# A change to a kernel

A Trainium2 kernel in raw Bass. Each change is traced through the code before it is run; then its result is given, and at the end why.

## The inputs

From the reference program:

~~~python
D_MODEL = 2048
BATCH = 1
SEQ = 256
DEPTH = 1
MIX_WIDTH = D_MODEL
DIFF_WIDTH = MIX_WIDTH // 2
MLA_WIDTH = MIX_WIDTH - DIFF_WIDTH
DH_DIFF = 64
DV_DIFF = 2 * DH_DIFF
H_DIFF = DIFF_WIDTH // DV_DIFF
QK_NOPE = 128
QK_ROPE = 64
QK_HEAD = QK_NOPE + QK_ROPE
V_MLA = 128
H_MLA = MLA_WIDTH // V_MLA
Q_LORA = 512
KV_LORA = 256
ROPE_THETA = 10000.0
D_FF = ((8 * D_MODEL + 3 * 256 - 1) // (3 * 256)) * 256
REL_BUCKETS = 32
REL_MAX_DIST = 128
Q_BLOCK = 128
EPS = 1e-6
Q_DIFF_COLS = H_DIFF * 2 * DH_DIFF
K_DIFF_COLS = H_DIFF * 2 * DH_DIFF
V_DIFF_COLS = H_DIFF * DV_DIFF
IN_COLS = Q_DIFF_COLS + K_DIFF_COLS + V_DIFF_COLS + Q_LORA + KV_LORA + QK_ROPE
N_MEM = 256
BRANCH_W = 1024
N_BRANCH = 3
CHUNK = 128
SG_GROUPS = 8
SG_GROUP_W = BRANCH_W // SG_GROUPS
SSM_GROUP_W = 16
SSM_GROUPS = BRANCH_W // SSM_GROUP_W
SSM_STATE = 64
XA_HEADS = 4
XA_HEAD_DIM = BRANCH_W // XA_HEADS
N_IN = 7 * BRANCH_W + N_BRANCH * D_MODEL
DT_MIN = 1e-3
DT_MAX = 1e-1
EIG_CLIP = 1e-4
def setup_inputs(seed=0):
    out = dict(first_inputs(seed))
    for name, value in second_inputs(seed + 1).items():
        if name != "x":
            out[name + "_2"] = value
    return out
def setup_inputs(seed=0):
    import zlib
    import numpy as np
    out = dict(_drawn_inputs(seed))
    spreads = {}
    factors = {'g_norm1': 8.0,
     'g_q_diff': 8.0,
     'g_k_diff': 8.0,
     'lambda_vecs': 8.0,
     'g_subln': 23.774,
     'g_q_a': 8.0,
     'g_kv_a': 8.0,
     'g_q_mla': 8.0,
     'g_k_mla': 8.0,
     'g_norm2': 7.068,
     'mem_norm_g_2': 41.711,
     'sg_ln_g_2': 42.456,
     'sg_ln_b_2': 64.0,
     'ssm_a_re_2': 64.0,
     'ssm_a_im_2': 26.352,
     'ssm_log_dt_2': 27.616,
     'ssm_b_re_2': 35.032,
     'ssm_b_im_2': 37.008,
     'ssm_c_re_2': 36.416,
     'ssm_c_im_2': 37.72,
     'glu_w_2': 27.0,
     'glu_b_2': 64.0,
     'pre_norm_g_2': 4.963,
     'post_norm_g_2': 8.0,
     'sg_w_2': 2.723,
     'sg_b_2': 8.0,
     'ssm_d_2': 8.0}
    for name, (base, spread) in spreads.items():
        noise = np.random.default_rng([zlib.crc32(name.encode()), seed]).standard_normal(out[name].shape)
        drawn = base * np.exp(spread * noise) if base else spread * noise
        out[name] = __import__('jax').numpy.asarray(drawn.astype(out[name].dtype))
    for name, factor in factors.items():
        out[name] = (out[name] * factor).astype(out[name].dtype)
    return out
~~~

## The kernel

This version passes the check below. Parts that the changes do not touch are left out, as marked.

~~~python
from contextlib import ExitStack, contextmanager
import numpy as np
import concourse.bass as bass
from concourse import mybir
F32 = mybir.dt.float32
F32R = mybir.dt.float32r
ALU = mybir.AluOpType
ACT = mybir.ActivationFunctionType
AXX = mybir.AxisListType.X
P = 128
SEQ = 256
TT = SEQ // P
D = 2048
KD = D // P
W = 512
# ... lines 16 to 19 left out
BW = 1024
IN2 = 7 * BW + 3 * D
SLOTS = 4
# ... lines 23 to 30 left out
ROWS = {}
# ... lines 32 to 38 left out
WIDE_ROWS = {"c": "c", "g_norm1": "g_norm1", "g_norm2": "g_norm2", "mem_g": "mem_norm_g_2", "pre_g": "pre_norm_g_2"}
ROW_DMAS = len(ROWS) - len(WIDE_ROWS) + 2
SMALL_DMAS = 8
S0 = "gggg"
S1 = "gagagaga"
A8 = "aaaaaaaa"
G8 = "gggggggg"
# ... lines 46 to 51 left out
PARTS6 = ["gb"] * 6 + ["g"] * 2
QUARTERS = 4
TAU = 64
# ... lines 55 to 60 stand in the diff
          "a0", "a1", "a2", "a3", "read2", "x0", "x1", "x2", "x3", "read3", "y00", "y01", "y10", "y11", "b0", "b1", "b2", "b3",
          "m0", "m1", "m2", "m3", "m4", "m5", "m6", "m7"])
TILE = {name: k for k, name in enumerate(TILES)}
LINKS = {('act', 'diff'): 2, ('dve', 'diff'): 8, ('dve', 'mla'): 4, ('pool', 'diff'): 2}
class Place:
    SERIES = ("raw", "ring", "fold", "unit", "block", "chunk", "ada", "head", "norm", "tanh", "high", "link")
    def __init__(self, engine, name, link):
        self.engine, self.name, self.sem = engine, name, link
# ... lines 69 to 75 left out
    def slot(self, series, slots):
        assert self.i is None or self.per.get(series, 0) % slots == 0
        return self.n[series] % slots
    def behind(self, start, u):
        return start + u - self.n["unit"]
    def landed(self):
        v = 16 * (self.n["raw"] // SLOTS + 1)
        return v if self.i is None else self.i * (16 * self.per["raw"] // SLOTS) + v
# ... lines 84 to 88 left out
    def loop(self, key, count, **per):
        if self.sem is not None:
            per["link"] = LINKS.get((self.name, key), 0)
        before = dict(self.n)
# ... lines 93 to 96 left out
        for s in self.SERIES:
            if s == "link" and self.n[s] - before[s] != per.get(s, 0):
                raise AssertionError(("LINK", self.name, key, self.n[s] - before[s]))
            assert self.n[s] - before[s] == per.get(s, 0), (self.name, key, s, self.n[s] - before[s])
            self.n[s] = before[s] + count * per.get(s, 0)
def build(nc, t, out):
    ctx = ExitStack()
    with ctx:
        def sb(name, shape, dt=F32, stack=ctx):
            return stack.enter_context(nc.sbuf_tensor(name, shape, dt))
        def sem(name):
            return ctx.enter_context(nc.semaphore(name))
        raw = sb("raw", [P, SLOTS, 2, W])
        w_hi = sb("w_hi", [P, SLOTS, 2, W], F32R)
        w_lo = sb("w_lo", [P, SLOTS, 2, W], F32R)
# ... lines 112 to 139 left out
        part_sums = sb("part_sums", [P, TT, 4])
# ... lines 141 to 146 left out
        with ExitStack() as ph:
            x_tok = sb("x_tok", [P, TT, D], stack=ph)
            m_tok = sb("m_tok", [P, TT, D], stack=ph)
            ring = sb("ring", [P, RING, AW], stack=ph)
            k_tok = sb("k_tok", [P, TT, BW], stack=ph)
# ... lines 152 to 176 left out
            lg = sb("lg", [P, 2, 2, W], stack=ph)
            bias_t = sb("bias_t", [P, HD, TT, SEQ], stack=ph)
        scaled_mla = lg[:, :, 1, 0:2 * P].rearrange("p s (a n) -> p s a n", a=TT)
# ... lines 180 to 188 stand in the diff
            y_x = y_ax[:, 2048:4096].rearrange("p (a n) -> p a n", a=TT)
            x1_back = y_ax[:, :].rearrange("p (a n) -> p a n", a=TT)
            uT = sb("uT", [P, 8, SEQ], stack=ph)
# ... lines 192 to 200 left out
            with ExitStack() as q:
                prep = sb("prep", [P, 8 * BW], stack=q)
# ... lines 203 to 213 left out
            with ExitStack() as q:
                m_hi = sb("m_hi", [P, KD, SEQ], F32R, stack=q)
            st = sb("st", [P, 2 * D], stack=ph)
# ... lines 217 to 227 stand in the diff
        psum = ctx.enter_context(nc.psum_tensor("psum", [P, 8, W], F32))
        line_dram = nc.dram_tensor("rel_line", (HD, P, W), F32, kind="Internal").ap()
        x1_dram = nc.dram_tensor("x1_kept", (P, TT * D), F32, kind="Internal").ap()
        landed = [sem(f"landed{i}") for i in range(SLOTS)]
        ring_landed = [sem(f"ring_landed{i}") for i in range(RING)]
        ring_used = sem("ring_used")
        raw_used, hi_ready, units_multiplied = sem("raw_used"), sem("hi_ready"), sem("units_multiplied")
# ... lines 235 to 243 left out
        rows_in, mem_in, x_in, small_in, gate_b_in = (sem(n) for n in ("rows_in", "mem_in", "x_in", "small_in", "gate_b_in"))
        consts_set, c_tanh = sem("consts_set"), sem("c_tanh")
        mem_scaled, x_scaled, comb_set = sem("mem_scaled"), sem("x_scaled"), sem("comb_set")
        line_summed, line_set, line_out, bias_in = (sem(n) for n in ("line_summed", "line_set", "line_out", "bias_in"))
# ... lines 248 to 252 left out
        head_out, head_scaled, head_oT, head_high, head_done = (sem("head_" + n) for n in ("out", "scaled", "oT", "high", "done"))
        latent_copied, latent_squared, pe_ready = sem("latent_copied"), sem("latent_squared"), sem("pe_ready")
        x1_in, x1_set, xn_set, x1_out, x1_block, x1_squared = (sem(n) for n in ("x1_in", "x1_set", "xn_set", "x1_out", "x1_block", "x1_squared"))
        hidden_set = sem("hidden_set")
        ssm_in, sgw_in, sgw_masked, parts_set, ln_in, side_in, pe_in = (
            sem(n) for n in ("ssm_in", "sgw_in", "sgw_masked", "parts_set", "ln_in", "side_in", "pe_in"))
# ... lines 259 to 265 left out
        merged_set, post_in, x1_back_in, out_squared, out_set, stored = (
            sem(n) for n in ("merged_set", "post_in", "x1_back_in", "out_squared", "out_set", "stored"))
# ... lines 268 to 275 left out
        def _(sp):
# ... lines 277 to 280 left out
            def load(seg, src=None):
                for kind in seg:
# ... lines 283 to 290 left out
                    s = pl.slot("raw", SLOTS)
# ... lines 292 to 304 left out
            load(G8, ["xa_wv", 0, W, W])
# ... lines 306 to 308 left out
            for b in range(3):
                load("gaga" if b < 2 else "gg", ["w_q_b", 0, b * W, W])
# ... lines 311 to 335 left out
            for part in (3, 1, 0, 2, 5, 4, 6):
                for b in range(2):
                    load(S0 + S0, ["w_in_2", 0, part * BW + b * W, W])
            for b in range(4):
                load(S0 + S0, ["w_in_2", 0, 7 * BW + b * W, W])
                load(S0, ["w_branch", 0, b * W, W])
            with pl.loop("branch2", 4, raw=12) as i:
                load(S0 + S0, ["w_in_2", 0, i * W + (7 * BW + 2 * D), W])
# ... lines 344 to 346 left out
            with pl.loop("branch1", 4, raw=12) as i:
                load(S0 + S0, ["w_in_2", 0, i * W + (7 * BW + D), W])
# ... lines 349 to 352 left out
            for a in range(TT):
                for h in range(2):
                    sp.wait_ge(out_set, 2 * a + h + 1)
                    sp.dma_start(tok_view(out)[:, a, h * BW:(h + 1) * BW], out_t[:, a, h * BW:(h + 1) * BW]).then_inc(stored, 16)
            sp.wait_ge(stored, 16 * 2 * TT)
        @block.tensor
        def _(pe):
            pl = Place(pe, "pe", None)
            pe.sem_inc(units_multiplied, SLOTS)
            pe.sem_inc(raw_used, SLOTS)
# ... lines 363 to 369 left out
            def turn(srcs, rows=P):
                bank = 4 + pl.slot("chunk", 2)
                pe.wait_ge(chunks_taken, pl.at("chunk", 1))
                for j, src in enumerate(srcs):
# ... lines 374 to 380 left out
            def operand_ready():
                pe.wait_ge(chunks_taken, pl.at("chunk", 2))
            def banks_free():
                operand_ready()
# ... lines 385 to 387 left out
            def begin(hi, lo, tile, units, width=W):
                state.update(hi=hi, lo=lo, tile=tile, u=0, units=units, width=width)
            def multiply(seg):
                for kind in seg:
                    if kind != "g":
                        pl.step("fold")
                        pl.step("ring" if kind == "b" else "raw")
                        continue
                    pl.step("raw")
                    b, u, units, width = pl.slot("block", 2), state["u"], state["units"], state["width"]
                    if u == 0:
                        pe.wait_ge(pair_taken[b], pl.at("block", 0) // 2 + 1 if pl.i is None else taken_value(b))
                    pe.wait_ge(raw_used, pl.at("raw", SLOTS))
                    s = pl.slot("unit", SLOTS)
                    for a in range(TT):
                        for kk in range(2):
                            k = state["tile"] + 2 * u + kk
                            cut = slice(a * P, (a + 1) * P)
                            for n, (x, w) in enumerate(((state["hi"], w_hi), (state["lo"], w_hi), (state["hi"], w_lo))):
                                last = pe.matmul(pair(b)[:, a, 0:width], x[:, k, cut], w[:, s, kk, 0:width],
                                                 start=(u == 0 and kk == 0 and n == 0),
                                                 stop=(u == units - 1 and kk == 1 and n == 2))
                    last.then_inc(units_multiplied, 1)
                    pl.step("unit")
                    state["u"] += 1
                    if state["u"] == units:
                        pl.step("block")
            def taken_value(b):
                return pl.i * (pl.per["block"] // 2) + (pl.n["block"] // 2 + 1)
            def sum_ada():
# ... lines 418 to 422 left out
                else:
                    pe.wait_ge(raw_used, pl.at("raw", SLOTS))
# ... lines 425 to 434 left out
            def turn_and_multiply(x, kinds, ready=None):
# ... lines 436 to 452 left out
                for u in range(8):
                    pe.wait_ge(chunks_taken, 2 + before + u + 1)
                    multiply(kinds[u] if isinstance(kinds, list) else kinds)
# ... lines 456 to 460 left out
            pe.wait_ge(rows_in, 16 * ROW_DMAS)
# ... lines 462 to 465 left out
            multiply("b" * KD)
# ... lines 467 to 469 left out
            operand_ready()
            for m in range(3):
                begin(x_hi, x_lo, 0, 8)
                multiply(B2)
                sum_ada()
                if m == 1:
# ... lines 476 to 478 left out
                    for j, k in enumerate((18, 8, 13, 20, 21)):
# ... lines 480 to 482 left out
            begin(x_hi, x_lo, 0, 8)
            multiply(G8)
# ... lines 485 to 488 left out
            for b in range(1, 8):
                begin(x_hi, x_lo, 0, 8, W if b < 7 else IN1 - 7 * W)
                multiply(B6)
# ... lines 492 to 496 left out
            def turn_weights(s, wgt, done, h):
                pe.wait_ge(done, h)
# ... lines 499 to 542 left out
            multiply(A8)
# ... lines 544 to 548 left out
            for b in range(3):
                begin(c_hi, c_lo, 0, 2)
                multiply("gaga" if b < 2 else "gg")
            for b in range(4):
                begin(c_hi, c_lo, 4, 1)
                multiply("ga")
            sum_ada()
            banks_free()
            def begin_mla(ahead):
# ... lines 558 to 565 left out
                for s in range(2):
# ... lines 567 to 569 left out
                    for a in range(TT):
                        to = psum[:, 4 * s + 2, a * SEQ:(a + 1) * SEQ]
                        pe.matmul(to, stT[:, s, 0, a * P:(a + 1) * P], stT[:, s, 0, SEQ:2 * SEQ], start=True, stop=False)
                        last = pe.matmul(to, stT[0:64, s, 1, a * P:(a + 1) * P], stT[0:64, s, 1, SEQ:2 * SEQ],
# ... lines 574 to 589 left out
            for b in range(4):
                begin(x_hi, x_lo, 0, 8)
                multiply(D_LATE if b in (0, 2) else D_EVEN)
                if b % 2:
                    sum_ada()
            def turn_hidden(n):
                pe.wait_ge(hidden_set, n)
                turn_all(hid, 4)
            def ffn_body(seg, n=None, last=False):
                begin(x_hi, x_lo, 0, 8)
                multiply(seg)
                multiply(seg)
                if n is not None:
                    turn_hidden(n)
                if last:
                    sum_ada()
                begin(x_hi, x_lo, 0, 8)
                multiply(S0 + S0)
            turn_and_multiply(xn, "ga", lambda u: pe.wait_ge(xn_set, 2 if u < 2 else 4))
            begin(x_hi, x_lo, 0, 8)
            multiply(S0 + S0)
            for b in range(1, 4):
# ... lines 612 to 627 stand in the diff
                if n >= 2:
                    pe.wait_ge(tile_free[n % 2], n // 2)
                return psum[:, 4 + n % 2, :]
            def turned_tile(name, srcs):
                to = tile(name)
                for j, src in enumerate(srcs):
                    last = pe.transpose(to[:, j * P:(j + 1) * P], src, ident[:, :])
# ... lines 635 to 637 left out
            def up_to(u):
                while pl.n["unit"] - first < u:
                    at = pl.n["unit"] - first
                    if at < 0:
                        if (at + DOWN2) % 10 == 0:
                            begin(f_hi, f_lo, 0, 10)
                    elif at >= F_END:
                        if (at - F_END) % 8 == 0:
                            begin(m_hi, m_lo, 0, 8)
                    elif at < XG_END:
                        if at % 8 == 0:
                            begin(x_hi, x_lo, 0, 8)
                    elif BR2_END <= at < GLU_END:
                        if at % 4 == 0:
                            begin(yb_hi, yb_lo, 0, 4)
                    else:
                        c = (at - (XG_END if at < BR2_END else GLU_END)) % 12
                        if c == 0:
                            begin(x_hi, x_lo, 0, 8)
                        elif c == 8:
                            begin(yo_hi, yo_lo, 0, 4)
                    multiply("g")
# ... lines 660 to 670 left out
            def read(k):
                pe.wait_ge(states_set, k + 1)
                to = tile(f"read{k}")
                for f in range(2):
                    for ri in range(2):
                        for q in range(4):
                            rows = slice(32 * q, 32 * q + 32)
                            last = pe.matmul(to[rows, f * SEQ:(f + 1) * SEQ], cT[:, ri, 2 * k + f, rows],
                                             states[:, :, ri, 4 * f + q, :], start=(ri == 0), stop=(ri == 1), skip_group_check=True)
                last.then_inc(tile_full, 1)
            def gate_z(k):
                to = tile(f"z{k}")
                for g in (2 * k, 2 * k + 1):
                    last = pe.matmul(to[:, g % 2 * 256:g % 2 * 256 + 256], sgT[:, g, :], y_x[:, :, g * P:(g + 1) * P],
# ... lines 685 to 689 left out
            def score(h):
                pe.wait_ge(q_turned, h + 1)
                to = tile(f"s{h}")
                for a in range(TT):
                    for j in range(2):
                        last = pe.matmul(to[:, a * SEQ:(a + 1) * SEQ], q_T[:, h % 2, j * SEQ + a * P:j * SEQ + (a + 1) * P],
# ... lines 696 to 700 left out
            def weigh_x(h):
                pe.wait_ge(x_wT_set, h + 1)
                to = tile(f"o{h}")
                for i in range(TT):
                    for kt in range(2):
                        last = pe.matmul(to[:, i * 256:(i + 1) * 256], x_wT[:, h % 2, kt * SEQ + i * P:kt * SEQ + (i + 1) * P],
                                         mem_v[:, kt, h * 256:(h + 1) * 256], start=(kt == 0), stop=(kt == 1))
                last.then_inc(tile_full, 1)
# ... lines 709 to 714 stand in the diff
                    turn_x(2 * b - 2 + j)
            up_to(4)
            turn_x(6)
# ... lines 718 to 722 left out
            operand_ready()
# ... lines 724 to 729 left out
            for at, name, wide in ((20, "B", wide_b), (24, "C", wide_c)):
# ... lines 731 to 735 left out
            for k in range(2):
                turned_tile(f"G{k}", [sgw[:, 4 * k + j, :] for j in range(4)])
# ... lines 738 to 814 left out
            pe.wait_ge(tile_free[0], TILE["x1"] // 2 + 1)
# ... lines 816 to 852 left out
        def _(act):
# ... lines 854 to 861 left out
            def split(seg, width=W):
                for kind in seg:
                    if kind == "g":
                        s, r = pl.slot("unit", SLOTS), pl.slot("raw", SLOTS)
                        act.wait_ge(landed[r], pl.landed())
                        act.wait_ge(units_multiplied, pl.at("unit", 1))
                        act.activation(w_hi[:, s, :, 0:width], raw[:, r, :, 0:width], ACT.Copy).then_inc(hi_ready, 1)
                        pl.step("unit")
                    pl.step("raw")
# ... lines 871 to 896 left out
            def all_multiplied():
                act.wait_ge(units_multiplied, pl.at("unit", SLOTS))
            def copy_out(dst, beyond, width=W):
                p = pl.slot("block", 2)
                act.wait_ge(units_multiplied, pl.at("unit", SLOTS - beyond))
# ... lines 902 to 906 left out
            def tanh_out(dst, beyond):
                p = pl.slot("block", 2)
                act.wait_ge(units_multiplied, pl.at("unit", SLOTS - beyond))
# ... lines 910 to 912 left out
            def mean_square(x, junk, slot):
                for a in range(TT):
                    last = act.activation(junk[a], x[:, a, :], ACT.Square, accum_out=stats[:, slot, a:a + 1])
# ... lines 916 to 934 left out
            split(G8)
# ... lines 936 to 939 left out
            split(S0)
            copy_out(k_tok[:, :, 0:W], 4)
            split(S0 + S0)
            copy_out(mem_v[:, :, 0:W], 4)
            split(S0 + S0)
            copy_out(k_tok[:, :, W:2 * W], 4)
            split(S0)
# ... lines 947 to 952 left out
            for b in range(1, 8):
                width = W if b < 7 else IN1 - 7 * W
                split(S0, width)
                copy_out(proj[:, :, (b - 1) * W:b * W], 4)
                split(S0, width)
# ... lines 958 to 960 left out
            act.wait_ge(line_out, 16)
            for slot, lo, hi in ((3, 3072, 3584), (4, 3584, 3840)):
                for a in range(TT):
                    last = act.activation(squares[:, a, 0:hi - lo], proj[:, a, lo:hi], ACT.Square, accum_out=stats[:, slot, a:a + 1])
# ... lines 965 to 968 left out
            for a in range(TT):
                act.activation(squares[:, a, :], proj[:, a, 0:D], ACT.Square).then_inc(qk_squared, 1)
# ... lines 971 to 982 left out
            def weights_diff(ahead):
                for s in range(2):
                    act.wait_ge(head_max, pl.at("head", ahead + s + 1))
                    for c in range(2):
                        for a in range(TT):
                            e = lg[:, s, c, a * SEQ:(a + 1) * SEQ]
                            k = 2 * c + a
                            last = act.activation(e, e, ACT.Exp, bias=small[:, s, k:k + 1], accum_out=small[:, s, 4 + k:5 + k])
                    last.then_inc(head_exp, 1)
            def end_diff(i, then):
                for s in range(2):
                    take_weights(s, stT[:, s, 1, :], pl.at("head", s + 1))
                for s in range(2):
                    act.wait_ge(head_out, pl.at("head", s + 1))
                    for a in range(TT):
                        last = act.activation(staged[:, s, 4 + a, :], psum[:, 4 * s + 3, a * P:(a + 1) * P], ACT.Square,
                                              scale=P ** -0.5, accum_out=stats[:, 5 + s, a:a + 1])
# ... lines 1000 to 1005 left out
            split(A8)
# ... lines 1007 to 1017 left out
            split("gaga")
            for b in range(1, 3):
                split("gaga" if b < 2 else "gg")
                copy_out(proj[:, :, (b - 1) * W:b * W], 2)
            split("ga")
            copy_out(proj[:, :, 2 * W:3 * W], 1)
            for b in range(1, 4):
                split("ga")
# ... lines 1026 to 1029 left out
            for a in range(TT):
                act.activation(squares[:, a, 0:1536], qm[:, a, :], ACT.Square).then_inc(latent_squared, 1)
            for a in range(TT):
                act.activation(lg[:, a, :, :].rearrange("p c (h n) -> p (c h) n", n=P),
                               kvm[:, a, :].rearrange("p (h n) -> p h n", n=256)[:, :, 0:P], ACT.Square).then_inc(latent_squared, 1)
# ... lines 1035 to 1041 left out
            def weights_mla(ahead):
                for s in range(2):
                    act.wait_ge(head_max, pl.at("head", ahead + s + 1))
                    for a in range(TT):
                        last = act.activation(lg[:, s, 0, a * SEQ:(a + 1) * SEQ], psum[:, 4 * s + 2, a * SEQ:(a + 1) * SEQ], ACT.Exp,
                                              bias=small[:, s, a:a + 1], scale=SC_MLA, accum_out=small[:, s, 4 + a:5 + a])
# ... lines 1048 to 1060 left out
            with pl.loop("mla", HD // 2 - 1, head=2) as i:
                end_mla(i, lambda: begin_mla(2))
                weights_mla(2)
                pl.step("head", 2)
            end_mla(HD // 2 - 1, lambda: None)
            pl.step("head", 2)
            def square_block(b, done):
                act.wait_ge(x1_block, done)
                for a in range(TT):
                    last = act.activation(hid[:, a, :], x1[:, a, b * W:(b + 1) * W], ACT.Square, accum_out=part_sums[:, a, b:b + 1])
                pl.link(last)
                act.sem_inc(x1_squared, 1)
            for b in range(4):
                seg = D_LATE if b in (0, 2) else D_EVEN
                split("g" * seg[:8].count("g"))
                if b:
                    square_block(b - 1, b)
                split("g" * seg[8:].count("g"))
            pl.step("block", 4)
            square_block(3, 4)
            pl.step("norm")
            all_multiplied()
            high_and_split(x_hi, "ga", lambda k: comb[:, 1, k:k + 1], lambda k: mod_cols[:, 2, k:k + 1])
            def high_hidden(at):
                for k in range(2):
                    high(f_hi[:, bass.ds(at + 2 * k, 2), :])
            def ffn_body(seg, at=None):
                split(seg + seg + S0)
                if at is not None:
                    high_hidden(at)
                    act.wait_ge(chunks_turned, pl.at("chunk", 0))
                tanh_out(hid[:, :, :], 4)
                split(S0)
            split(S0)
            tanh_out(hid[:, :, :], 4)
            split(S0)
            pl.step("block", 2)
            for b in range(3):
                ffn_body(S1, b * 4)
                pl.step("block", 2)
# ... lines 1101 to 1116 stand in the diff
                split("g" * (first + u + LEAD - pl.n["unit"]))
            def take(name, dst):
                n = TILE[name]
# ... lines 1120 to 1128 left out
            def copy_to(dst, ready, b):
                p = pl.slot("block", 2)
                act.wait_ge(units_multiplied, pl.at("unit", SLOTS - LEAD))
# ... lines 1132 to 1137 left out
            def tanh_gate():
                p = pl.slot("block", 2)
                act.wait_ge(units_multiplied, pl.at("unit", SLOTS - LEAD))
# ... lines 1141 to 1160 left out
            def exp_x(h):
                n, s = TILE[f"s{h}"], h % 2
                act.wait_ge(x_max, h + 1)
                for a in range(TT):
                    last = act.activation(x_w[:, s, a * SEQ:(a + 1) * SEQ], psum[:, 4 + n % 2, a * SEQ:(a + 1) * SEQ], ACT.Exp,
                                          bias=small[:, s, a:a + 1], scale=SC_X, accum_out=small[:, s, 4 + a:5 + a])
# ... lines 1167 to 1175 left out
            def gelu_square(k):
                act.wait_ge(y_summed, k + 1)
                act.activation(gel[:, :, :], uT[:, 2 * k:2 * k + 2, :], ACT.Square, scale=0.044715 ** 0.5).then_inc(y_squared, 1)
            def gelu_tanh(k):
                act.wait_ge(y_poly, k + 1)
# ... lines 1181 to 1186 stand in the diff
                for j in range(2):
                    up_to(10 * b + 4 + 2 * j - DOWN2)
                    high_x(2 * b - 2 + j)
            up_to(0)
            square_block(3, 8)
            up_to(4)
            high_x(6)
# ... lines 1194 to 1200 stand in the diff
            up_to(16)
            copy_to(y_a, bx_copied, 1)
            up_to(18)
# ... lines 1204 to 1280 left out
            act.wait_ge(units_multiplied, first + BR0_END + SLOTS)
# ... lines 1282 to 1304 left out
            act.wait_ge(units_multiplied, first + BR2_END + SLOTS)
# ... lines 1306 to 1308 left out
            act.wait_ge(units_multiplied, first + GLU_END + SLOTS)
# ... lines 1310 to 1319 left out
            for b in range(4):
                split("g" * max(0, first + min(F_END + 8 * b + 8 + LEAD, OUT_END) - pl.n["unit"]))
                p = pl.slot("block", 2)
                act.wait_ge(units_multiplied, first + F_END + 8 * b + 8 + SLOTS)
                for a in range(TT):
                    last = act.activation(gel[:, :, :], pair(p)[:, a, :].rearrange("p (k t) -> p k t", k=2), ACT.Square,
                                          accum_out=part_sums[:, a, b:b + 1])
# ... lines 1327 to 1330 left out
        def _(dve):
            pl = Place(dve, "dve", dve_link)
            link = pl.link
            def work(seg, width=W):
                for kind in seg:
                    r = pl.slot("raw", SLOTS)
                    if kind == "g":
                        s = pl.slot("unit", SLOTS)
                        dve.wait_ge(hi_ready, pl.at("unit", 1))
                        dve.tensor_tensor(w_lo[:, s, :, 0:width], raw[:, r, :, 0:width], w_hi[:, s, :, 0:width].bitcast(F32),
                                          ALU.subtract).then_inc(raw_used, 1)
                        pl.step("unit")
                    else:
                        g, k = pl.n["fold"] // KD, pl.n["fold"] % KD
                        to, c = sums_of(g), c_act[:, 2, k:k + 1]
                        if kind == "b":
                            s = pl.slot("ring", RING)
                            src = ring[:, s, :]
                            dve.wait_ge(ring_landed[s], 16 * (pl.n["ring"] // RING + 1))
                            dve.wait_ge(ring_used, pl.at("ring", RING))
                            before = g - 1 if g < BY_RING else g
                        else:
                            src = raw[:, r, :, :].rearrange("p a n -> p (a n)")
                            dve.wait_ge(landed[r], pl.landed())
                            dve.wait_ge(raw_used, pl.at("raw", SLOTS))
                            before = g
                        if k:
                            last = dve.scalar_tensor_tensor(to, src, c, to, ALU.mult, ALU.add)
                        else:
                            if before > 0:
                                dve.wait_ge(ada_summed, before)
                            last = dve.tensor_scalar(to, src, c, None, ALU.mult)
                        pl.step("fold")
                        if kind == "b":
                            last.then_inc(ring_used, 1)
                            pl.step("ring")
                            continue
                        last.then_inc(raw_used, 1)
                    pl.step("raw")
# ... lines 1370 to 1399 left out
            def scale_tokens(dst, src, slot, done):
                dve.wait_ge(norm_given, pl.at("norm", 1))
                pl.step("norm")
                for a in range(TT):
                    dve.tensor_scalar(dst[:, a, :], src[:, a, :], stats[:, slot, a:a + 1], None, ALU.mult).then_inc(done, 1)
# ... lines 1405 to 1597 left out
            def rotate(dst, x, tmp, cos, sin):
                lo, hi = (slice(0, 32),), (slice(32, 64),)
                at = (slice(None),) * (len(x.shape) - 1)
                x1, x2, d1, d2 = x[at + lo], x[at + hi], dst[at + lo], dst[at + hi]
                dve.tensor_tensor(d1, x1, cos, ALU.mult)
# ... lines 1603 to 1605 left out
                link(dve.tensor_tensor(tmp, x1, sin, ALU.mult))
# ... lines 1607 to 1663 left out
            def add_gated(b, beyond, signal=True):
                p = pl.slot("block", 2)
                cut = slice(b * W, (b + 1) * W)
                dve.wait_ge(units_multiplied, pl.at("unit", SLOTS - beyond))
# ... lines 1668 to 1671 left out
                link(dve.tensor_tensor(x1[:, :, cut], x1[:, :, cut], xn[:, :, cut], ALU.add))
                if signal:
                    dve.sem_inc(x1_block, 1)
            dve.wait_ge(x1_in, 16)
            for b in range(4):
                seg = D_LATE if b in (0, 2) else D_EVEN
                work(seg[:8])
                if b > 0:
                    add_gated(b - 1, seg[:8].count("g"))
                work(seg[8:])
# ... lines 1682 to 1687 left out
            dve.sem_inc(x1_set, 1)
            def sum_parts(slot, sem, count):
                dve.wait_ge(sem, count)
                dve.tensor_reduce(stats[:, slot, 0:TT], part_sums[:, :, :], AXX, ALU.add).then_inc(norm_asked, 1)
# ... lines 1692 to 1694 left out
            for cut in (slice(0, W), slice(W, D)):
                for a in range(TT):
                    dve.tensor_scalar(xn[:, a, cut], x1[:, a, cut], stats[:, 8, a:a + 1], None, ALU.mult).then_inc(xn_set, 1)
# ... lines 1698 to 1702 left out
            def gate_hidden():
                p = pl.slot("block", 2)
                dve.wait_ge(tanh_ready, pl.at("tanh", 1))
                dve.scalar_tensor_tensor(hid[:, :, :], hid[:, :, :], 1.0, pair(p), ALU.add, ALU.mult).then_inc(pair_taken[p], 1)
                pl.step("block")
            def up_hidden(beyond):
                p = pl.slot("block", 2)
                dve.wait_ge(units_multiplied, pl.at("unit", SLOTS - beyond))
                dve.wait_ge(pair_taken[1 - p], taken_now(1 - p))
                dve.scalar_tensor_tensor(hid[:, :, :], hid[:, :, :], 0.5, pair(p), ALU.mult, ALU.mult).then_inc(pair_taken[p], 1)
                pl.step("block")
                pl.step("tanh")
                dve.wait_ge(pair_taken[p], taken_now(p))
                dve.sem_inc(hidden_set, 1)
                dve.sem_inc(tanh_used, 1)
            def low_hidden(at):
                for k in range(2):
                    cut = bass.ds(at + 2 * k, 2)
                    low(f_hi[:, cut, :], f_lo[:, cut, :])
            def ffn_body(seg, at=None, g=None):
                work(seg)
                if at is not None:
                    up_hidden(4)
                work(seg + S0)
                if at is not None:
                    low_hidden(at)
# ... lines 1729 to 1731 left out
                work(S0)
            work(S0)
            gate_hidden()
            work(S0)
            for b in range(1, 4):
# ... lines 1737 to 1745 stand in the diff
                work(S0 + S0)
            work(S0)
            add_gated(3, 4, False)
            work(S0 + S0)
            gate_hidden()
# ... lines 1751 to 1758 stand in the diff
            th = acc[:, :, :]
            def gate_into(dst, b, by=0.5):
                p = pl.slot("block", 2)
# ... lines 1762 to 1869 left out
            def merge(c, first_branch=False):
                g = pl.slot("block", 2)
                dve.wait_ge(tanh_ready, pl.at("tanh", 1))
                dve.wait_ge(units_multiplied, pl.at("unit", SLOTS - LEAD))
# ... lines 1874 to 1880 left out
                dve.sem_inc(tanh_used, 1)
                dve.sem_inc(merged_set, 1)
                pl.step("block", 2)
# ... lines 1884 to 1889 stand in the diff
                for j in range(2):
                    up_to(10 * b + 4 + 2 * j - DOWN2)
                    low_x(2 * b - 2 + j)
            up_to(0)
            add_gated(3, LEAD)
            dve.sem_inc(x1_set, 1)
# ... lines 1896 to 1901 left out
            dve.wait_ge(norm_given, pl.at("norm", 1))
            pl.step("norm")
            dve.tensor_scalar(gate_rs[:, :], stats[:, 9, 0:TT], 0.125, None, ALU.mult)
# ... lines 1905 to 1912 stand in the diff
            up_to(36)
            dve.wait_ge(v_copied, 2)
            for a in range(TT):
# ... lines 1916 to 1929 left out
            dve.wait_ge(ln_in, 32)
# ... lines 1931 to 1936 left out
            link(dve.tensor_tensor(y_x, y_x, ln_rows[:, 0:1, :].to_broadcast([P, TT, BW]), ALU.mult))
            up_to(46)
            link(dve.tensor_tensor(y_x, y_x, ln_rows[:, 1:2, :].to_broadcast([P, TT, BW]), ALU.add))
# ... lines 1940 to 2115 left out
            for b in range(2):
# ... lines 2117 to 2119 left out
                dve.wait_ge(units_multiplied, pl.at("unit", SLOTS - LEAD))
# ... lines 2121 to 2151 left out
            dve.wait_ge(post_in, 16)
            for b in range(4):
                work("g" * max(0, first + min(F_END + 8 * b + 8 + LEAD, OUT_END) - pl.n["unit"]))
# ... lines 2155 to 2165 left out
            dve.wait_ge(x1_back_in, 16)
            for a in range(TT):
                for h in range(2):
                    half = slice(h * BW, (h + 1) * BW)
# ... lines 2170 to 2172 left out
        def _(pool):
# ... lines 2174 to 2178 left out
            for name, (at, n) in ROWS.items():
# ... lines 2180 to 2182 left out
                if name in ("g_q_diff", "g_k_diff"):
                    for j in range(2):
                        pool.dma_start(v_rows[at:at + 1, j * 64:j * 64 + 64], src.unsqueeze(0)).then_inc(rows_in, 16)
                else:
                    pool.dma_start(v_rows[at:at + n, :], src[0:n * P].rearrange("(k n) -> k n", n=P)).then_inc(rows_in, 16)
            pool.dma_start(rb_rows[:, :], t["rel_bias"]).then_inc(small_in, 16)
            pool.dma_start(onehot[:, :], t["onehot"]).then_inc(small_in, 16)
            pool.dma_start(lv_rows[:, :, :].rearrange("p a n -> p (a n)"), t["lambda_vecs"].partition_broadcast(P)).then_inc(small_in, 16)
            for k, name in enumerate(("ssm_a_re_2", "ssm_a_im_2")):
                pool.dma_start(sm[:, k, :], t[name].rearrange("(j g) n -> j (g n)", g=2)).then_inc(small_in, 16)
            pool.dma_start(ldt[:, :], t["ssm_log_dt_2"].rearrange("(j g) -> j g", g=2)).then_inc(small_in, 16)
            for k, name in enumerate(("cos", "sin")):
# ... lines 2195 to 2205 left out
            pool.dma_start(gate_row[:, :], t["b_ada"][2 * D:3 * D].partition_broadcast(P)).then_inc(gate_b_in, 16)
            pool.wait_ge(line_set, 1)
            pool.dma_start(line_dram, rb_line[:, :].unsqueeze(1).to_broadcast([HD, P, W])).then_inc(line_out, 16)
            pool.wait_ge(line_out, 16)
# ... lines 2210 to 2213 left out
            for k, name in enumerate(("g_q_mla", "g_k_mla")):
                pool.dma_start(pe_gain[:, k, :], t[name][P:P + 64].partition_broadcast(P)).then_inc(pe_in, 16)
# ... lines 2216 to 2225 left out
            inverse_root(None, 32, 192)
            pool.wait_ge(head_done, 2 + 16)
            pool.dma_start(x1[:, :, :], tok_view(t["x"])).then_inc(x1_in, 16)
# ... lines 2229 to 2244 stand in the diff
            f3 = [ssm_cols[:, 3 + k, :].unsqueeze(2).to_broadcast([P, 32, 16]) for k in range(2)]
            for k, sign in ((0, ALU.subtract), (1, ALU.add)):
                pool.tensor_tensor(prep_t[0], prep_b[0], f3[k], ALU.mult)
                pl.link(pool.tensor_tensor(prep_t[1], prep_b[1], f3[1 - k], ALU.mult))
                pl.link(pool.tensor_tensor(prep_t[0], prep_t[0], prep_t[1], sign))
                b_to = wide_b[k].rearrange("p (j g h) -> p j g h", g=2, h=16)
                c_to = wide_c[k].rearrange("p (f g n) -> p f g n", g=2, n=64)
                for g in range(2):
                    pool.tensor_scalar(b_to[:, :, g, :], prep_t[0], side[:, g:g + 1], None, ALU.mult)
                for g in range(2):
                    last = pool.tensor_scalar(c_to[:, :, g, :], prep_c[k], side[:, 2 + g:3 + g], 1.0 if k == 0 else -1.0, ALU.mult, ALU.mult)
                pl.link(last)
            pool.sem_inc(parts_set, 1)
            pool.wait_ge(sgw_in, 16)
            pool.affine_select(out=sgw, in_=sgw, compare_op=ALU.is_ge, fill=0.0, base=0, pattern=[[0, 8], [-1, P]],
                               channel_multiplier=1).then_inc(sgw_masked, 1)
            def phases(k):
                b, cut = k % 2, slice(8 * k, 8 * k + 8)
                if k >= 2:
                    pool.wait_ge(phases_used, k - 1)
                    spare = bT[:, :, 0:2, :].rearrange("p r f n -> p r (f n)")
                else:
                    spare = prep[:, 0:512].rearrange("p (r n) -> p r n", r=2)
# ... lines 2268 to 2272 left out
                while n < TAU:
                    old, new = e[:, :, :, 0:n], e[:, :, :, n:2 * n]
                    cos, sin = (e[:, i:i + 1, :, n - 1:n].to_broadcast([P, 2, 8, n]) for i in range(2))
                    tmp = spare[:, :, 0:8 * n].rearrange("p r (j t) -> p r j t", t=n)
                    pool.tensor_tensor(new, old, cos, ALU.mult)
                    pl.link(pool.tensor_tensor(tmp, old, sin, ALU.mult))
                    pool.tensor_tensor(new[:, 0], new[:, 0], tmp[:, 1], ALU.subtract)
                    pl.link(pool.tensor_tensor(new[:, 1], new[:, 1], tmp[:, 0], ALU.add))
                    n *= 2
# ... lines 2282 to 2287 stand in the diff
            pool.dma_start(glu_row, t["glu_b_2"].partition_broadcast(P)).then_inc(glu_row_in, 16)
            phases(2)
            phases(3)
            pool.wait_ge(yb_set, 2)
            pool.dma_start(gate_row[:, :], t["post_norm_g_2"].partition_broadcast(P)).then_inc(post_in, 16)
# ... lines 2293 to 2299 stand in the diff
    rel = np.arange(-(SEQ - 1), SEQ)
    n = np.abs(rel)
    large = 8 + (np.log(np.maximum(n, 1).astype(np.float32) / np.float32(8)) / np.float32(np.log(16.0)) * np.float32(8)).astype(np.int32)
# ... lines 2303 to 2310 left out
_FLAT = ("c", "b_ada", "g_norm1", "g_q_diff", "g_k_diff", "lambda_vecs", "g_subln", "g_q_a", "g_kv_a", "g_q_mla", "g_k_mla",
         "g_norm2", "pre_norm_g_2", "post_norm_g_2", "mem_norm_g_2", "sg_ln_g_2", "sg_ln_b_2", "sg_b_2", "ssm_log_dt_2",
# ... lines 2313 to 2338 left out
~~~

## The check

Each version is built for the chip and then run in the instruction-level simulator with its race detector on. The run must end, and the outputs must be finite and agree with the reference within bounds. A version can fail by a data race, a semaphore race, a deadlock, NaN or inf, wrong values, a read of memory that it has not written, or a refusal by the build. The simulator fills memory that was never written with NaN and refuses most reads of bytes that still belong to an earlier tile. The race detector takes semaphore waits and drains, with what follows from them, as order. Queue order serves between TensorE's matmuls and transposes, except in the row-tile case below; on another engine it does not order a compute instruction's write after an earlier compute instruction's read, whatever the distance. It also counts as data races, when nothing orders them, two engines on one PSUM bank and 32-partition quadrant, reads included; two matmuls from different row tiles of one tiling mode into one bank and quadrant; and two Pool instructions in which different Q7 cores both read or both write the same 16 partitions, the cores being counted from each operand's start partition. A wait on an engine's compute instruction covers its earlier compute instructions. Most reads of SBUF or PSUM bytes last written under another tensor's name are refused, padding included.

## Change 1, to the kernel above

~~~diff
--- before.py
+++ after.py
@@ -55,6 +55,7 @@
 PHASE_BLOCKS = SEQ // TAU
 LEAD = 4
 DOWN2 = 40
+DOWN1_END = 32 + 64 + 10 + 32 + 6 * 16 + 4 * 12
 XG_END, BR0_END, BR2_END, GLU_END, F_END, OUT_END = 112, 160, 208, 216, 264, 296
 TILES = (["bx0", "bx1", "bx2", "bx3", "B0", "B1", "B2", "B3", "C0", "C1", "C2", "C3", "G0", "G1", "z0", "z1", "z2", "z3",
           "read0", "q0", "q1", "s0", "w0", "s1", "q2", "o0", "w1", "s2", "q3", "o1", "w2", "s3", "o2", "w3", "o3", "read1",
@@ -180,9 +181,9 @@
         with ExitStack() as ph:
             x1 = sb("x1", [P, TT, D], stack=ph)
             xn = sb("xn", [P, TT, D], stack=ph)
+            hid = sb("hid", [P, TT, W], stack=ph)
             f_hi = sb("f_hi", [P, 24, SEQ], F32R, stack=ph)
             f_lo = sb("f_lo", [P, 24, SEQ], F32R, stack=ph)
-            hid = sb("hid", [P, TT, W], stack=ph)
         with ExitStack() as ph:
             y_ax = sb("y_ax", [P, 4096], stack=ph)
             y_a = y_ax[:, 0:2048].rearrange("p (a n) -> p a n", a=TT)
@@ -217,11 +218,11 @@
             states = st[:, :].rearrange("p (b r j t) -> p b r j t", b=PHASE_BLOCKS, r=2, t=TAU)
         ln_rows = gate_row[:, :].rearrange("p (k n) -> p k n", k=2)
         prep_t = [prep[:, k * 512:(k + 1) * 512].rearrange("p (j h) -> p j h", h=16) for k in range(2)]
-        prep_b = [prep[:, BW + k * 512:BW + (k + 1) * 512].rearrange("p (j h) -> p j h", h=16) for k in range(2)]
-        prep_c = [prep[:, 2 * BW + k * 512:2 * BW + (k + 1) * 512].rearrange("p (f n) -> p f n", n=64) for k in range(2)]
-        wide_b = [prep[:, (3 + k) * BW:(4 + k) * BW] for k in range(2)]
-        wide_c = [prep[:, (5 + k) * BW:(6 + k) * BW] for k in range(2)]
-        sgw = prep[:, 7 * BW:8 * BW].rearrange("p (g n) -> p g n", n=P)
+        prep_b = [prep[:, 6 * BW + k * 512:6 * BW + (k + 1) * 512].rearrange("p (j h) -> p j h", h=16) for k in range(2)]
+        prep_c = [prep[:, 7 * BW + k * 512:7 * BW + (k + 1) * 512].rearrange("p (f n) -> p f n", n=64) for k in range(2)]
+        wide_b = [prep[:, (2 + k) * BW:(3 + k) * BW] for k in range(2)]
+        wide_c = [prep[:, (4 + k) * BW:(5 + k) * BW] for k in range(2)]
+        sgw = prep[:, BW:2 * BW].rearrange("p (g n) -> p g n", n=P)
         acc_a = acc[:, :, :].rearrange("p a n -> p (a n)")
         def sums_of(g):
             return acc_b[:, :] if g < BY_RING and g % 2 == 0 else acc_a
@@ -612,16 +613,19 @@
                 ffn_body(S1, b, b % 2 == 1)
             with pl.loop("ffn", 2, raw=16, unit=16, block=2, chunk=2) as i:
                 ffn_body(S0, i + 4)
+            begin(f_hi, f_lo, 0, 12)
+            multiply("gg")
             turn_hidden(6)
+            multiply(G8)
             operand_ready()
-            for b in range(4):
+            multiply("gg")
+            for b in range(1, 4):
                 begin(f_hi, f_lo, 0, 12)
                 multiply("g" * 12)
+            assert pl.n["unit"] == DOWN1_END
             ffn_body(S0)
             with pl.loop("ffn2", 4, raw=16, unit=16, block=2, chunk=2) as i:
                 ffn_body(S0, i + 7)
-            turn_hidden(11)
-            operand_ready()
             first = pl.n["unit"] + DOWN2
             def tile(name):
                 n = TILE[name]
@@ -709,6 +713,10 @@
             def turn_x(k):
                 pe.wait_ge(x1_block, 4 + k // 2 + 1)
                 turn([x1[:, a, (2 * k + j) * P:(2 * k + j + 1) * P] for j in range(2) for a in range(TT)])
+            up_to(2 - DOWN2)
+            turn_hidden(11)
+            up_to(8 - DOWN2)
+            operand_ready()
             for b in range(1, 4):
                 for j in range(2):
                     up_to(10 * b + 4 + 2 * j - DOWN2)
@@ -1101,16 +1109,15 @@
             with pl.loop("ffn", 2, raw=16, unit=16, block=2, chunk=2, tanh=1) as i:
                 ffn_body(S0, i * 4 + 12)
                 pl.step("block", 2)
+            split(S0 + "gg")
             high_hidden(20)
-            for b in range(4):
-                split("g" * 12)
+            split("g" * 42)
             pl.step("block", 4)
             ffn_body(S0)
             pl.step("block", 2)
             with pl.loop("ffn2", 4, raw=16, unit=16, block=2, chunk=2, tanh=1) as i:
                 ffn_body(S0, i * 4)
                 pl.step("block", 2)
-            high_hidden(16)
             pl.step("block", 4)
             first = pl.n["unit"] + DOWN2
             def up_to(u):
@@ -1181,6 +1188,8 @@
                 act.activation(gel[:, :, :], gel[:, :, :], ACT.Tanh, scale=0.7978845608028654).then_inc(y_tanh, 1)
             def high_x(k):
                 high(x_hi[:, 2 * k:2 * k + 2, :], [col("pre_g", 2 * k), col("pre_g", 2 * k + 1)])
+            up_to(2 - DOWN2)
+            high_hidden(16)
             for b in range(1, 4):
                 up_to(10 * b - DOWN2)
                 square_block(b - 1, 4 + b)
@@ -1194,7 +1203,7 @@
             up_to(5)
             high_x(7)
             up_to(8)
-            act.wait_ge(x1_out, 16)
+            act.wait_ge(x1_out, 16 * 4)
             act.wait_ge(rs_set, 1)
             pl.step("norm")
             copy_to(y_a, bx_copied, 0)
@@ -1737,9 +1746,11 @@
                 ffn_body(S1, b * 4 - 4, {1: 10, 3: 11}.get(b))
             with pl.loop("ffn", 2, raw=16, unit=16, block=2, chunk=2, high=2, tanh=1) as i:
                 ffn_body(S0, i * 4 + 12)
-            up_hidden(0)
+            work(S0)
+            up_hidden(4)
+            work("gg")
             low_hidden(20)
-            work(S0 + S0 + S0)
+            work("gg" + S0)
             for b in range(1, 4):
                 work(S0)
                 add_gated(b - 1, 4, False)
@@ -1751,8 +1762,6 @@
             work(S0)
             with pl.loop("ffn2", 4, raw=16, unit=16, block=2, chunk=2, high=2, tanh=1) as i:
                 ffn_body(S0, i * 4)
-            up_hidden(0)
-            low_hidden(16)
             first = pl.n["unit"] + DOWN2
             def up_to(u):
                 work("g" * (first + u + LEAD - pl.n["unit"]))
@@ -1884,6 +1893,10 @@
                 pl.step("tanh")
             def low_x(k):
                 low(x_hi[:, 2 * k:2 * k + 2, :], x_lo[:, 2 * k:2 * k + 2, :], True)
+            up_to(-DOWN2)
+            up_hidden(LEAD)
+            up_to(2 - DOWN2)
+            low_hidden(16)
             for b in range(1, 4):
                 up_to(10 * b - DOWN2)
                 add_gated(b - 1, LEAD)
@@ -1905,8 +1918,8 @@
             link(dve.tensor_scalar(half_rs[:, :], stats[:, 9, 0:TT], 0.5, None, ALU.mult))
             dve.sem_inc(rs_set, 1)
             pl.step("block", 6)
+            up_to(30)
             dve.wait_ge(phases_set, 1)
-            up_to(30)
             rotate_drive(0)
             up_to(34)
             rotate_drive(1)
@@ -2229,16 +2242,18 @@
             inverse_root(8, TT, D)
             pool.wait_ge(x1_set, 1)
             pool.dma_start(gate_row[:, :], t["b_ada"][5 * D:6 * D].partition_broadcast(P)).then_inc(gate_b_in, 16)
-            pool.wait_ge(x1_set, 2)
+            pool.wait_ge(units_multiplied, DOWN1_END + SLOTS)
             for k, name in enumerate(("ssm_b_re_2", "ssm_b_im_2")):
                 pool.dma_start(prep_b[k], t[name].rearrange("(j g) p h -> (g p) j h", g=2)).then_inc(ssm_in, 16)
             for k, name in enumerate(("ssm_c_re_2", "ssm_c_im_2")):
                 pool.dma_start(prep_c[k], t[name].rearrange("(f g) h n -> (g h) f n", g=8)).then_inc(ssm_in, 16)
+            kept = x1_dram.rearrange("p (a n) -> p a n", a=TT)
+            for b in range(4):
+                pool.wait_ge(x1_block, 4 + b + 1)
+                pool.dma_start(kept[:, :, b * W:(b + 1) * W], x1[:, :, b * W:(b + 1) * W]).then_inc(x1_out, 16)
+            pool.wait_ge(x1_set, 2)
+            pool.dma_start(sgw, t["sg_w_2"].rearrange("g q k -> q g k")).then_inc(sgw_in, 16)
             inverse_root(9, TT, D)
-            pool.dma_start(x1_dram, x1[:, :, :].rearrange("p a n -> p (a n)")).then_inc(x1_out, 16)
-            pool.dma_start(sgw, t["sg_w_2"].rearrange("g q k -> q g k")).then_inc(sgw_in, 16)
-            for k, name in enumerate(("sg_ln_g_2", "sg_ln_b_2")):
-                pool.dma_start(ln_rows[:, k, :], t[name].partition_broadcast(P)).then_inc(ln_in, 16)
             pool.wait_ge(ssm_in, 16 * 4)
             pool.wait_ge(side_in, 16)
             pool.wait_ge(ssm_cols_set, 1)
@@ -2282,6 +2297,8 @@
                 pl.link(pool.tensor_tensor(turn_64[:, b], e[:, :, :, TAU - 1], ssm_cols[:, 2:3, cut].to_broadcast([P, 2, 8]), ALU.mult))
                 pool.sem_inc(phases_set, 1)
             phases(0)
+            for k, name in enumerate(("sg_ln_g_2", "sg_ln_b_2")):
+                pool.dma_start(ln_rows[:, k, :], t[name].partition_broadcast(P)).then_inc(ln_in, 16)
             inverse_root(10, TT, 1)
             phases(1)
             pool.wait_ge(z_taken, 1)
@@ -2293,7 +2310,7 @@
             pool.wait_ge(merged_set, 9)
             pool.dma_start(y_ax[:, :], x1_dram).then_inc(x1_back_in, 16)
             inverse_root(11, TT, D)
-            for s_, n_ in ((rows_in, 16 * ROW_DMAS), (x1_back_in, 16), (line_out, 16), (x1_out, 16), (post_in, 16)):
+            for s_, n_ in ((rows_in, 16 * ROW_DMAS), (x1_back_in, 16), (line_out, 16), (x1_out, 16 * 4), (post_in, 16)):
                 pool.wait_ge(s_, n_)
 _OUT = (1, SEQ, D)
 def constants():
~~~

### Trace

1. The hunks, in order.
   - A new constant, `DOWN1_END`.
   - `hid` moves ahead of `f_hi` and `f_lo` in its stack.
   - The `prep` sub-views are reordered: `sgw` at 1 BW, `wide_b` at 2-4, `wide_c` at 4-6, `prep_b` at 6, `prep_c` at 7.
   - PE: the first two units of down projection 1 run before `turn_hidden(6)`, with `operand_ready()` after eight more. Down projection 2 is arranged likewise around `turn_hidden(11)`.
   - ACT: `high_hidden(20)` and `high_hidden(16)` come six units in. The `x1_out` wait becomes 64.
   - DVE: `up_hidden` and `low_hidden` shift by 4 and 6 units. The `phases_set` wait moves below `up_to(30)`.
   - Pool: the SSM loads wait on `units_multiplied`. `x1` goes out in four DMAs, `sgw` loads before `inverse_root(9)`, the `ln_rows` loads follow `phases(0)`, and the final wait is 64.

2. The constant. The PE units are: four memory blocks 32; eight projection blocks 64; w_q_b 3*2 plus 4*1 = 10; four output blocks 32; six FFN groups of 16 = 96; four down blocks of 12 = 48. The sum is 282. The assert sits just after the down loop, so it holds. The semaphore starts at SLOTS through `pe.sem_inc(units_multiplied, SLOTS)`, so a wait for 286 means 282 units finished.

3. Down 1 on PE. `multiply("gg")`, `multiply(G8)` and `multiply("gg")` make 12 units, matching `begin(f_hi, f_lo, 0, 12)`. Units 0-1 read tiles 0-3, hidden group 1 of six, two chunks each. Are they taken? `turn` waits `chunks_taken` at n+1, and `operand_ready` at n+2 means all taken. So each turn proves that the chunk two back is taken, and group 5's turns cover group 4 and earlier. G8 reads tiles 4-19. The last of these is group 5, whose two chunks are proven by the two turns of `turn_hidden(6)`. Tiles 20-23 follow `operand_ready()`. Every operand is ready before its read.

4. Can this form a cycle? Let e be the first down unit. DVE does `work(S0)`, then `up_hidden(4)`, which waits for everything but the last four units: the up block. It then raises `hidden_set` to 6. PE needs units e and e+1, both inside that S0. ACT's `split(S0 + "gg")` ends at e+5. That needs `units_multiplied` of n+1, so e+1 finished, and PE does that before the turn. ACT then waits for the turned chunks, which need `hidden_set` and group 5's chunks taken. DVE's "gg" needs ACT's e+5, and `low_hidden(20)` follows ACT's high part. Nothing waits on itself. The totals are 4+2+42 = 48 on ACT and 4+2+2+4 = 12 for DVE's first block.

5. PSUM. Down block 0 writes the pair that the gate held, while DVE still reads the up pair. PE waits `pair_taken[b]`, and `gate_hidden` gave that pair back earlier. Down block 1 wants the up pair, released by `up_hidden`. The chunks live in banks 4 and 5, `bank = 4 + pl.slot("chunk", 2)`, apart from the pair being accumulated, so a transpose mid-group does not clear its written bits.

6. Down 2. `up_to(2 - DOWN2)` starts at -40, where `(at + DOWN2) % 10 == 0` begins the block. Units 0-1 read tiles 0-3 (group 7). `turn_hidden(11)` proves group 10, and `up_to(8 - DOWN2)` reads tiles 4-15. `operand_ready()` precedes tiles 16-19. ACT reaches 6 units, needing two finished; DVE reaches 4, runs `up_hidden(LEAD)`, then 6. The schedule is the same as in step 4. The block order on DVE stays up_hidden, then add_gated, provided the omitted lines 1762-1869 hold only definitions.

7. `hid` after its last turn. ACT's `square_block` uses it as scratch. PE's read is over because `high_hidden(16)` follows both turned chunks on ACT. The bytes under `hid` are now 32-36 KiB past the start of `x1` (x1 16, xn 16). Any DVE writes of a later tensor there come after `norm_given`. That follows the root, which follows the summed parts, which follow `x1_squared` from ACT's last square. This orders DVE.

8. Where does `prep` lie? x1 is 0-16 KiB, xn 16-32, hid 32-36, f_hi 36-60, f_lo 60-84. `y_ax` and `uT` take 24 KiB, and lines 192-200 are left out, so the base cannot be read off. The new order fits a base of 56 KiB: prep_t over f_hi tiles 20-23, sgw to wide_c over f_lo 0-19, prep_b on f_lo 20-23 (80-84), prep_c past the end.

9. Given that base, is the early load safe? The second FFN writes tiles 0-15 (`i * 4`), then 16-19, and down 2 uses 10 units, tiles 0-19. Tiles 20-23 are last read in down 1, and 286 covers those matmuls. DVE's earlier write of f_lo is before PE's read, so the same wait covers it. Bytes past f_lo belonged only to phases finished before the FFN. The old position of `hid` would have been hit at 80-84, which explains its move.

10. Remaining `prep` views. `sgw` is loaded, and `wide_*` written, after `x1_set` 2. DVE raises that after `add_gated(3, LEAD)`, which waits for all of down 2. `st` and `m_hi` may share bytes with the new place of `sgw`. PE reads `sgw` in G0 and G1, ahead of the z and read tiles; the writes into `st` and lines 203-213 are left out, so this overlap cannot be settled from what is printed.

11. `x1` to DRAM. Each DMA waits `x1_block` at 5 to 8, incremented behind a `link` on the block's last add. Four DMAs share `x1_out`, but both printed waits ask for 64. By the Trainium skill's DMA page, only the full count proves that the data landed, and 64 is the full count of four. ACT's `copy_to(y_a, ...)` comes after it, so the overwrite of x1 is ordered. The shapes agree at [P, 2, 512] on both sides.

12. Pool's order. Up to 286 nothing needs Pool beyond what it does before that wait: `inverse_root(8)` is already given and the `gate_row` load is issued. `inverse_root(9)` now follows the x1 DMAs, whose issue waits only on blocks that precede the sum it needs. The `ln_rows` loads overwrite `gate_row` after `x1_set` 2, when the last gated add is over. DVE waits `ln_in` 32 after `up_to(36)` and after `phases_set` 1, which `phases(0)` raises before the loads. No circle. Moving `up_to(30)` ahead of `phases_set` only removes a stall.

13. Weighing. Counts, waits and bank uses close. The riskiest new access is the SSM load into the tail of `prep` during the second FFN. It closes by `pool.wait_ge(units_multiplied, DOWN1_END + SLOTS)` with tiles 20-23 unused, on the layout of step 8. The residual risk is a data race from a hidden overlay of `sgw` or of the early loads. The forecast is a pass.

Verdict before the run: it passes the check (chance of passing: 72 in 100).

### Result

The version failed with a data race.

~~~text
RaceCondition: Single-core race (core 0)
WRITE(hid) without proper synchronization with prior op WRITE(ring) that updates ring_landed0 to 512, but this WRITE only waited on ring_landed0 >= 496. The prior op is SDMA packets on HWDGE queue of SP (qSPDynamicHW) engines 0,1,2,3,4,5,6,7,8,9,10,11,12,13,14,15 (#259 on engine 0).
Prior Instruction I-572 :  SP DMACopy wait:S[ring_used]>=125 out=[dt.float32@ring_set:[[4096, 128], [1, 1024]]] in=[dt.float32@in_w_ada_set+18882560:[[12288, 128], [1, 1024]]] queue=qSPDynamicHW mode=Copy oob_is_err=True cce_op=AluOpType.bypass single_packet=False ant_dge_precooked=True  update:S[ring_landed0]+=16
Current Instruction I-12511 : ACT Activation wait:S[x1_block]>=1 out=[dt.float32@hid_set:[[1024, 128], [1, 512]], dt.float32@part_sums_set:[[8, 128], [1, 1]]] in=[dt.float32@x1_set:[[4096, 128], [1, 512]], 0, 1, 0] func=ActivationFunctionType.Square 
~~~

## Trying a fix

The message sets ACT's first `square_block` write to `hid` (`x1_block` >= 1) against SP's load of `ring` slot 0, which raises `ring_landed0` to 512; only 496 is covered. The wait `ring_used` >= 125 makes it load 124, so `RING` is 4. `x_tok` and `m_tok` take 32 KiB and `ring` lies at 32-48. The change puts `hid` behind `x1` and `xn`, at 32-36: slot 0. The output blocks likely still fold from the ring, so `x1_block` 1 precedes load 124's fold. A repair must keep `hid` off the live ring and off the early loads into `prep_b` and `prep_c`. Between `f_hi` and `f_lo` it takes 56-60, and `f_lo` stays at 60-84. Its old place, 80-84, would meet `prep_b` on the likely base of 56; waiting for the ring would reorder the output blocks.

~~~diff
--- before.py
+++ after.py
@@ -182,6 +182,6 @@
             x1 = sb("x1", [P, TT, D], stack=ph)
             xn = sb("xn", [P, TT, D], stack=ph)
+            f_hi = sb("f_hi", [P, 24, SEQ], F32R, stack=ph)
             hid = sb("hid", [P, TT, W], stack=ph)
-            f_hi = sb("f_hi", [P, 24, SEQ], F32R, stack=ph)
             f_lo = sb("f_lo", [P, 24, SEQ], F32R, stack=ph)
         with ExitStack() as ph:
~~~

`hid` leaves 32-48 KiB, and `f_hi` returns to its passing place, first written in the FFN. The space total is unchanged. On a base of 56, the bytes of `prep` that `hid` shares are only those of `prep_t`, which Pool writes after `inverse_root(9)`, behind ACT's last square. The early loads keep the same relation to `f_lo`. The risk is an attention tensor at 56-60 in left-out lines, or another overlay of `prep` that the first race hid. Chance of passing: 77 in 100.

The patched version passed the check.

The run confirms that `hid` between `f_hi` and `f_lo` is in order under the check; the patched version was not run on a chip. The patch cures the fault and gives up none of the change's overlaps. The base of 56 was a guess at left-out lines, and a pass does not prove it. On that base `spare` for `k < 2`, `prep[:, 0:512]`, is a second view of the bytes of `prep_t`, and Pool writes it after `inverse_root(9)` too.

## Why change 1 failed

The rule is in the message: an engine's write to the bytes of an earlier SP DMA needs a wait that covers that DMA. The Trainium skill's DMA page agrees that only the full count proves that the data landed. Before the change `hid` lay behind `f_lo`, off the ring, and `f_hi`, filled only in the FFN, covered the ring's place. A chip could be harmed: squares that land after the load and before the fold enter the adaLN sums (not run).

The trace in hindsight. Step 7 failed: under "`hid` after its last turn" it followed the new bytes only forward. Step 9 then took the old place at 80 to 84 KiB as what "explains its move". No step asked which tensor held 32 to 36 KiB before, or when `hid` is first written. Step 13's "Counts, waits and bank uses close" was therefore false for the waits, and it sought the remaining risk in `prep` rather than in `hid`.

The code shows more than the "likely" of the try. In the output projection ACT runs `split("g" * seg[:8].count("g"))`. An "a" would step ACT's `raw` count, so the kinds it drops can only be "b", ring folds, and DVE runs `work(seg[8:])` after `add_gated`. The message settles the order for load 124: its fold waits for `ring_landed0` at 512, while the wait on `x1_block` covers only 496.

In the patched version step 8's layout shifts: `f_hi` is at 32 to 56 KiB and `hid` at 56 to 60, while `f_lo` stays, so step 9's argument about tiles 20 to 23 of `f_lo` is unaffected. The counts in steps 2 to 4 and 6 recount correctly.

To carry over. When a tensor moves within an overlaid SBUF stack, list what the earlier stack held at its new bytes. Find the first write of any kind to those bytes, scratch outputs included, and check that it is ordered behind every earlier use of them, DMAs, reads and writes alike.
